# A change to a kernel

A Trainium2 kernel in Tile. Each change is traced through the code before it is run; then its result is given, and at the end why.

## The inputs

From the reference program:

~~~python
D_MODEL = 1024
BATCH = 1
SEQ = 256
DEPTH = 2
MEM_LEN = 256
CONV_WIDTH = 256
CONV_K = 3
RET_HEADS = 4
RET_QK_DIM = 64
RET_V_DIM = 128
RET_CHUNK = 128
RET_QK = RET_HEADS * RET_QK_DIM
RET_V = RET_HEADS * RET_V_DIM
ROPE_BASE = 10000.0
SG_GROUPS = 4
SG_GROUP_DIM = 64
SG_WIDTH = SG_GROUPS * SG_GROUP_DIM
SG_CHUNK = 128
N_BRANCH = 3
XA_HEADS = 4
XA_HEAD_DIM = D_MODEL // XA_HEADS
D_FF = -(-8 * D_MODEL // (3 * 256)) * 256
EPS = 1e-6
IN_WIDTHS = (CONV_WIDTH, CONV_WIDTH, CONV_WIDTH,
             RET_QK, RET_QK, RET_V, RET_V,
             2 * SG_WIDTH,
             N_BRANCH * D_MODEL)
IN_COLS = int(sum(IN_WIDTHS))
IN_SPLITS = [int(s) for s in np.cumsum(IN_WIDTHS)[:-1]]
kernel_name = "hybrid_conv_retention_sgu_xattn_block"
_drawn_inputs = setup_inputs
def setup_inputs(seed: int = 0) -> dict:
    key = jax.random.key(seed)
    ks = jax.random.split(key, 32)
    L = DEPTH
    f32 = jnp.float32
    def w(k, shape, fan_in):
        return jax.random.normal(k, shape, f32) * (fan_in ** -0.5)
    def gain(k, shape):
        return 1.0 + 0.02 * jax.random.normal(k, shape, f32)
    return {
        "x": jax.random.normal(ks[0], (BATCH, SEQ, D_MODEL), f32),
        "mem": jax.random.normal(ks[1], (BATCH, MEM_LEN, D_MODEL), f32),
        "norm_mix": gain(ks[2], (L, D_MODEL)),
        "w_in": w(ks[3], (L, D_MODEL, IN_COLS), D_MODEL),
        "conv_w": 0.5 * jax.random.normal(ks[4], (L, CONV_K, CONV_WIDTH), f32),
        "w_a_out": w(ks[5], (L, CONV_WIDTH, D_MODEL), CONV_WIDTH),
        "ret_gn": gain(ks[6], (L, RET_V)),
        "w_b_out": w(ks[7], (L, RET_V, D_MODEL), RET_V),
        "sg_ln": gain(ks[8], (L, SG_WIDTH)),
        "sg_w": w(ks[9], (L, SG_GROUPS, SG_CHUNK, SG_CHUNK), SG_CHUNK),
        "sg_b": 1.0 + 0.1 * jax.random.normal(ks[10], (L, SG_GROUPS, SG_CHUNK), f32),
        "w_c_out": w(ks[11], (L, SG_WIDTH, D_MODEL), SG_WIDTH),
        "w_o": w(ks[12], (L, D_MODEL, D_MODEL), D_MODEL),
        "norm_xa": gain(ks[13], (L, D_MODEL)),
        "norm_mem": gain(ks[14], (L, D_MODEL)),
        "xa_q": w(ks[15], (L, D_MODEL, D_MODEL), D_MODEL),
        "xa_k": w(ks[16], (L, D_MODEL, D_MODEL), D_MODEL),
        "xa_v": w(ks[17], (L, D_MODEL, D_MODEL), D_MODEL),
        "xa_o": w(ks[18], (L, D_MODEL, D_MODEL), D_MODEL),
        "norm_ffn": gain(ks[19], (L, D_MODEL)),
        "w1": w(ks[20], (L, D_MODEL, D_FF), D_MODEL),
        "w3": w(ks[21], (L, D_MODEL, D_FF), D_MODEL),
        "w2": w(ks[22], (L, D_FF, D_MODEL), D_FF),
        "final_norm": gain(ks[23], (D_MODEL,)),
    }
def setup_inputs(seed=0):
    import zlib
    import numpy as np
    out = dict(_drawn_inputs(seed))
    spreads = {}
    factors = {'ret_gn': 6.311,
     'sg_ln': 8.0,
     'norm_xa': 8.0,
     'norm_mem': 8.0,
     'norm_ffn': 3.065,
     'final_norm': 2.906}
    for name, (base, spread) in spreads.items():
        noise = np.random.default_rng([zlib.crc32(name.encode()), seed]).standard_normal(out[name].shape)
        drawn = base * np.exp(spread * noise) if base else spread * noise
        out[name] = __import__('jax').numpy.asarray(drawn.astype(out[name].dtype))
    for name, factor in factors.items():
        out[name] = (out[name] * factor).astype(out[name].dtype)
    return out
~~~

## The kernel

This version passes the check below. Lines that stand in the diff are not repeated here, as marked.

~~~python
import math
from contextlib import ExitStack
import numpy as np
import concourse.bass as bass
import concourse.tile as tile
from concourse import mybir
from concourse.masks import make_identity
from concourse._compat import with_exitstack
F32 = mybir.dt.float32
F32R = mybir.dt.float32r
AF = mybir.ActivationFunctionType
ALU = mybir.AluOpType
AX = mybir.AxisListType
P = 128
D = 1024
S = 256
L = 2
KT = D // P
# ... lines 19 to 28 stand in the diff
    nc = tc.nc
    V, A, G, T = nc.vector, nc.scalar, nc.gpsimd, nc.tensor
    const = ctx.enter_context(tc.tile_pool(name="const", bufs=1))
# ... lines 32 to 38 stand in the diff
    def f32(t):
        return t.bitcast(F32)
# ... lines 41 to 88 stand in the diff
        else:
# ... lines 90 to 213 stand in the diff
            r = slice(64 * (h % 2), 64 * (h % 2) + 64)
            hp = h // 2
            T.matmul(ps[:, 0:256], qkT[r, 1, hp, 0:P], qkT[r, 0, hp, :], start=True, stop=True)
# ... lines 217 to 238 stand in the diff
        su = mb[:, 10].rearrange("p (b d) -> p b d", b=2)
# ... lines 240 to 253 stand in the diff
        rs8 = wrk.tile([P, 8], F32, tag="rs8", name="rs8")
        os_ = []
        for b in range(2):
            ps = pss.tile([P, 512], F32, tag="sm", name=f"o{l}_{b}")
            os_.append(ps)
            for h in range(4):
                hs = slice(h * P, (h + 1) * P)
                T.matmul(ps[:, hs], scT[:, h, b * P:(b + 1) * P], vs[:, 0, hs], start=True, stop=(b == 0))
                if b:
                    T.matmul(ps[:, hs], scT[:, h, 256:384], vs[:, 1, hs], start=False, stop=True)
            for h in range(4):
                V.bn_stats(st8[:, 4 * b + h], ps[:, h * P:(h + 1) * P])
                V.bn_aggr(mv8[:, 4 * b + h], st8[:, 4 * b + h])
        A.activation(rs8, mv8[:, :, 1], AF.Sqrt, bias=eps)
        V.reciprocal(rs8, rs8)
        for b in range(2):
            for h in range(4):
                i = 4 * b + h
                V.tensor_scalar(rr[:, b, h], os_[b][:, h * P:(h + 1) * P], mv8[:, i, 0:1], rs8[:, i:i + 1],
# ... lines 273 to 353 stand in the diff
            pp = wrk.tile([P, 2, S], F32, tag="pp", name="pp", bufs=2)
            sm = wrk.tile([P, 2], F32, tag="sm2", name="sm2", bufs=4)
            for b in range(2):
                A.activation(pp[:, b], ps[:, b], AF.Exp, bias=mx[:, b:b + 1], scale=rs[:, 0, b:b + 1],
                             accum_out=sm[:, b:b + 1])
# ... lines 359 to 410 stand in the diff
    inv = f(10000.0) ** (-np.arange(half, dtype=f) / f(half))
    ang = (np.arange(S, dtype=f)[:, None] * inv[None, :]).astype(f).astype(np.float64)
    c, s = np.cos(ang), np.sin(ang)
    cs = np.stack([np.concatenate([c, c], 1), np.concatenate([-s, s], 1)], 1).astype(f)
    cs = cs.reshape(2, P, 2, 64).transpose(1, 0, 2, 3)
    lg = np.log(1.0 - np.exp2(-5.0 - np.arange(4)))
    m, cc = np.arange(P)[:, None], np.arange(S)[None, :]
    d = np.where(cc >= m, np.exp(lg[:, None, None] * np.maximum(cc - m, 0)), 0.0) * 0.125
    dec = d.transpose(1, 0, 2).astype(f)
    tril = (np.arange(P)[None, :] >= np.arange(P)[:, None]).astype(f)
    return np.ascontiguousarray(cs), np.ascontiguousarray(dec), tril
def _rows(w, width):
    k, n = w.shape
    return w.reshape(k // P, P, n // width, width).transpose(1, 2, 0, 3).reshape(P, -1)
# ... lines 425 to 440 stand in the diff
    import concourse.bacc as _bacc
    from concourse.bass_utils import run_bass_kernel_spmd as _run
    x = {n: np.asarray(v) for n, v in inputs.items()}
    cs, dec, tril = _tables()
    par = [_cols(x[n]) for n in ("norm_mix", "norm_xa", "norm_mem", "norm_ffn", "ret_gn")]
    par.append(_cols(x["conv_w"].reshape(L, -1)))
    par.append(x["sg_b"].transpose(2, 0, 1))
    par = np.concatenate(par, 2)
    par = np.concatenate([par, np.zeros((P, L, NPAR - par.shape[2]), np.float32)], 2)
    tok = lambda t: t[0].T.reshape(KT, P, S).transpose(1, 0, 2)
    arrays = {
        "ws": np.concatenate([_stream(x, l) for l in range(L)], 0),
        "xT": tok(x["x"]),
        "memT": tok(x["mem"]),
        "par": par,
        "gfin": x["final_norm"].reshape(KT, P).T,
        "cs": cs,
        "dec": dec,
        "tril": tril,
        "wsT": x["sg_w"].transpose(3, 0, 1, 2),
        "sgg": x["sg_ln"],
    }
    arrays = {n: np.ascontiguousarray(v) for n, v in arrays.items()}
    nc = _bacc.Bacc("TRN2", target_bir_lowering=False, num_devices=1)
    aps = {n: nc.dram_tensor(f"in_{n}", v.shape, mybir.dt.from_np(v.dtype), kind="ExternalInput").ap()
           for n, v in arrays.items()}
    out = nc.dram_tensor("out_0", (P, KT, S), F32, kind="ExternalOutput").ap()
    with tile.TileContext(nc) as tc:
        decoder_trunk(tc, aps, out)
    r = _run(nc, [{f"in_{n}": v for n, v in arrays.items()}], core_ids=[0])
    o = r.results[0]["out_0"]
    return np.ascontiguousarray(o.transpose(1, 0, 2).reshape(D, S).T).reshape(1, S, D)
~~~

## The check

Each version is built for the chip and then run in the instruction-level simulator with its race detector on. The run must end, and the outputs must be finite and agree with the reference within bounds. A version can fail by a data race, a semaphore race, a deadlock, NaN or inf, wrong values, a read of memory that it has not written, or a refusal by the build. The simulator fills memory that was never written with NaN and refuses most reads of bytes that still belong to an earlier tile. Tile gives a tile its slot at its first write; tiles of one tag take their slots in the order in which the code first writes them, while other ready work may be reordered; a deadlock over slots is found when the kernel is built.

## Change 1, to the kernel above

~~~diff
--- before.py
+++ after.py
@@ -19,10 +19,10 @@
 FF = 2816
 FT = FF // P
 EPS = 1e-6
-RAWW = 1024
 TW = 1024
 LAYER_COLS = 163840
 NPAR = 48
+WARM = 10
 IN = dict(ax=0, ac=256, ab=512, q=768, k=1024, v=1280, g=1792, z=2304, gates=2816)
 @with_exitstack
 def decoder_trunk(ctx: ExitStack, tc: tile.TileContext, a, out):
@@ -32,7 +32,7 @@
     res = ctx.enter_context(tc.tile_pool(name="res", bufs=1))
     wts = ctx.enter_context(tc.tile_pool(name="wts", bufs=3))
     wrk = ctx.enter_context(tc.tile_pool(name="wrk", bufs=2))
-    psm = ctx.enter_context(tc.tile_pool(name="psm", bufs=4, space=bass.MemoryType.PSUM))
+    psm = ctx.enter_context(tc.tile_pool(name="psm", bufs=2, space=bass.MemoryType.PSUM))
     pss = ctx.enter_context(tc.tile_pool(name="pss", bufs=4, space=bass.MemoryType.PSUM))
     def tt(e, o, x, y, op):
         e.tensor_tensor(o, x, y, op=op)
@@ -41,48 +41,65 @@
     def mid(t, n):
         return t.unsqueeze(1).broadcast_to([t.shape[0], n, t.shape[1]])
     ws = a["ws"]
-    state = dict(pos=0, hi=None, lo=None, raw=None)
+    state = dict(pos=0, hi=None, lo=None)
+    later = []
     def weights(cols):
         pos = state["pos"]
-        if pos % RAWW == 0:
-            state["raw"] = wts.tile([P, RAWW], F32, tag="raw", name=f"raw{pos}", bufs=5)
-            nc.sync.dma_start(state["raw"], ws[pos // RAWW])
         if pos % TW == 0:
-            r = state["raw"][:, pos % RAWW: pos % RAWW + TW]
+            raw = wts.tile([P, TW], F32, tag="raw", name=f"raw{pos}", bufs=5)
+            nc.sync.dma_start(raw, ws[pos // TW])
+            if pos >= 4 * TW and later:
+                later.pop(0)()
             state["hi"] = wts.tile([P, TW], F32R, tag="hi", name=f"hi{pos}", bufs=4)
             state["lo"] = wts.tile([P, TW], F32R, tag="lo", name=f"lo{pos}", bufs=4)
-            A.activation(state["hi"], r, AF.Copy)
-            tt(V, state["lo"], r, f32(state["hi"]), ALU.subtract)
+            A.activation(state["hi"], raw, AF.Copy)
+            tt(V, state["lo"], raw, f32(state["hi"]), ALU.subtract)
         o = pos % TW
         state["pos"] = pos + cols
         return state["hi"][:, o:o + cols], state["lo"][:, o:o + cols]
-    def acc_T(rows, xh, xl, k, first, last):
-        wh, wl = weights(2 * P * len(rows))
-        for b, ps in enumerate(rows):
-            for i in range(2):
-                n = 2 * b + i
-                w1, w2 = wh[:, n * P:(n + 1) * P], wl[:, n * P:(n + 1) * P]
-                st = first and i == 0
-                sp = last and i == 1
-                T.matmul(ps[:, i], w1, xh, start=st, stop=False, skip_group_check=True)
-                T.matmul(ps[:, i], w1, xl, start=False, stop=False, skip_group_check=True)
-                T.matmul(ps[:, i], w2, xh, start=False, stop=sp, skip_group_check=True)
-    def chunk_T(xh, xl, kt, width, name):
-        rows = [psm.tile([P, 2, S], F32, tag="mm", name=f"{name}{b}") for b in range(width // 256)]
+    def chunk_T(xs, kt, name, n=2):
+        ps = psm.tile([P, 2, 2, S], F32, tag="mm", name=name)
         for k in range(kt):
-            acc_T(rows, xh[:, k], xl[:, k], k, k == 0, k == kt - 1)
-        return rows
-    def chunk_N(xh, xl, name):
-        rows = [psm.tile([P, 512], F32, tag="mm", name=f"{name}{b}") for b in range(2)]
+            wh, wl = weights(n * P)
+            x = xs(k)
+            for i in range(n):
+                c = slice(i * P, (i + 1) * P)
+                T.matmul(ps[:, i].rearrange("p t s -> p (t s)"), wh[:, c], x.rearrange("p t s -> p (t s)"),
+                         start=(k == 0), stop=False, skip_group_check=True)
+                T.matmul(ps[:, i, 1], wl[:, c], x[:, 0], start=False, stop=(k == kt - 1), skip_group_check=True)
+        return ps
+    def chunk_N(xs, name):
+        ps = psm.tile([P, 2, 512], F32, tag="mm", name=name)
         for k in range(KT):
             wh, wl = weights(512)
-            for b, ps in enumerate(rows):
+            x = xs(k)
+            for b in range(2):
                 sl = slice(b * P, (b + 1) * P)
-                T.matmul(ps, xh[:, k, sl], wh, start=(k == 0), stop=False)
-                T.matmul(ps, xl[:, k, sl], wh, start=False, stop=False)
-                T.matmul(ps, xh[:, k, sl], wl, start=False, stop=(k == KT - 1))
-        return rows
-    def split(hi, lo, x, scale=None):
+                T.matmul(ps[:, b], x[:, 0, sl], wh, start=(k == 0), stop=False)
+                T.matmul(ps[:, b], x[:, 1, sl], wh, start=False, stop=False)
+                T.matmul(ps[:, b], x[:, 0, sl], wl, start=False, stop=(k == KT - 1))
+        return ps
+    def chunk_y(xs, kt, name):
+        ps = pss.tile([P, 2, S], F32, tag="sm", name=name)
+        for k in range(kt):
+            wh, wl = weights(256)
+            x = xs(k)
+            for i in range(2):
+                c = slice(i * P, (i + 1) * P)
+                T.matmul(ps[:, i], wh[:, c], x[:, 0], start=(k == 0 and i == 0), stop=False, skip_group_check=True)
+                T.matmul(ps[:, i], wh[:, c], x[:, 1], start=False, stop=False, skip_group_check=True)
+                T.matmul(ps[:, i], wl[:, c], x[:, 0], start=False, stop=(k == kt - 1 and i == 1),
+                         skip_group_check=True)
+        return ps
+    def of(t, k0=0):
+        return lambda k: t[:, k0 + k]
+    def summed(ps, n=2, bufs=4):
+        t = wrk.tile([P, 2, S], F32, tag="ev", name="ev", bufs=bufs)[:, 0:n]
+        A.activation(t, ps[:, 0:n, 1], AF.Copy)
+        tt(V, t, ps[:, 0:n, 0], t, ALU.add)
+        return t
+    def split(hl, x, scale=None):
+        hi, lo = (hl[:, 0], hl[:, 1]) if len(hl.shape) == 3 else (hl[:, :, 0], hl[:, :, 1])
         if scale is None:
             A.activation(hi, x, AF.Copy)
             tt(V, lo, x, f32(hi), ALU.subtract)
@@ -90,124 +107,126 @@
             A.activation(hi, x, AF.Copy, scale=scale)
             V.scalar_tensor_tensor(lo, x, scale, f32(hi), ALU.mult, ALU.subtract)
     xT = res.tile([P, KT, S], F32, name="xT")
+    xs = res.tile([P, KT, 2, S], F32R, name="xs")
     par = const.tile([P, L, NPAR], F32, name="par")
-    gfin = const.tile([P, KT], F32, name="gfin")
     A.dma_start(par, a["par"])
     for j in range(4):
-        A.dma_start(xT[:, 2 * j:2 * j + 2], a["xT"][:, 2 * j:2 * j + 2])
+        (nc.sync if j < 1 else A).dma_start(xT[:, 2 * j:2 * j + 2], a["xT"][:, 2 * j:2 * j + 2])
+    ones = const.tile([P, P], F32, name="ones")
+    V.memset(ones, 1.0)
+    eps = const.tile([P, 1], F32, name="eps")
+    V.memset(eps, EPS)
+    warm = pss.tile([P, 512], F32, tag="sm", name="warm")
+    for i in range(WARM):
+        T.matmul(warm[:, 0:P], ones, ones, start=(i == 0), stop=(i == WARM - 1))
+    ident = const.tile([P, P], F32, name="ident")
+    make_identity(nc, ident)
     cs = const.tile([P, 2, 2, 64], F32, name="cs")
     dec = const.tile([P, 4, S], F32, name="dec")
     tril = const.tile([P, P], F32, name="tril")
     sgg = const.tile([P, L, 256], F32, name="sgg")
-    G.dma_start(cs, a["cs"])
-    G.dma_start(dec, a["dec"])
-    G.dma_start(tril, a["tril"])
-    G.dma_start(sgg, a["sgg"].partition_broadcast(P))
-    G.dma_start(gfin, a["gfin"])
-    ident = const.tile([P, P], F32, name="ident")
-    make_identity(nc, ident)
-    ones = const.tile([P, P], F32, name="ones")
-    V.memset(ones, 1.0)
-    eps = const.tile([P, 1], F32, name="eps")
-    V.memset(eps, EPS)
+    gfin = const.tile([P, KT], F32, name="gfin")
+    for t, n in ((cs, "cs"), (dec, "dec"), (tril, "tril"), (gfin, "gfin")):
+        later.append(lambda t=t, n=n: nc.sync.dma_start(t, a[n]))
+    later.append(lambda: nc.sync.dma_start(sgg, a["sgg"].partition_broadcast(P)))
     def param(l, name):
         o, n = dict(g_mix=(0, 8), g_xa=(8, 8), g_mem=(16, 8), g_ffn=(24, 8), gn=(32, 4),
                     conv=(36, 6), sgb=(42, 4))[name]
         return par[:, l, o:o + n]
     def add_squares(acc, x, first):
+        sq = wrk.tile([P, 2, S], F32, tag="sq", name="sq", bufs=2)
+        tt(G, sq, x, x, ALU.mult)
         if first:
-            tt(G, acc, x, x, ALU.mult)
+            tt(G, acc, sq[:, 0], sq[:, 1], ALU.add)
         else:
-            sq = wrk.tile([P, 2, S], F32, tag="sq", name="sq", bufs=1)
-            tt(G, sq, x, x, ALU.mult)
-            tt(G, acc, acc, sq, ALU.add)
-    def rstd_rows(acc, name, rb=None):
+            for i in range(2):
+                tt(G, acc, acc, sq[:, i], ALU.add)
+    def rstd_rows(accs, name, rb=None):
         ps = pss.tile([P, 512], F32, tag="sm", name=f"{name}_ps")
-        for i in range(2):
-            T.matmul(ps[:, :S], ones, acc[:, i], start=(i == 0), stop=(i == 1))
+        for i, acc in enumerate(accs):
+            T.matmul(ps[:, :S], ones, acc, start=(i == 0), stop=(i == len(accs) - 1))
         if rb is None:
             rb = wrk.tile([P, S], F32, tag="rb", name=name, bufs=2)
         A.activation(rb, ps[:, :S], AF.Sqrt, scale=1.0 / D, bias=eps)
         V.reciprocal(rb, rb)
         return rb
-    def rstd_cols(acc, name):
-        ps = pss.tile([P, 512], F32, tag="sm", name=f"{name}_ps")
-        for b in range(2):
-            for i in range(2):
-                T.matmul(ps[:, b:b + 1], acc[:, i, b * P:(b + 1) * P], ones[:, 0:1],
-                         start=(i == 0), stop=(i == 1))
+    def columns(rb, name):
+        ps = pss.tile([P, 2, P], F32, tag="sm", name=f"{name}_ps")
+        for b in range(2):
+            T.transpose(ps[:, b], rb[:, b * P:(b + 1) * P], ident)
         rn = wrk.tile([P, 2], F32, tag="rn", name=name, bufs=2)
-        A.activation(rn, ps[:, 0:2], AF.Sqrt, scale=1.0 / D, bias=eps)
-        V.reciprocal(rn, rn)
+        V.tensor_copy(rn, ps[:, :, 0])
         return rn
-    xh = res.tile([P, KT, S], F32R, name="xh")
-    xl = res.tile([P, KT, S], F32R, name="xl")
     def prepare(j, acc, gain):
         for n in (2 * j, 2 * j + 1):
-            split(xh[:, n], xl[:, n], xT[:, n], gain[:, n:n + 1])
+            split(xs[:, n], xT[:, n], gain[:, n:n + 1])
         add_squares(acc, xT[:, 2 * j:2 * j + 2], j == 0)
     def new_acc(name):
-        return wrk.tile([P, 2, S], F32, tag="acc", name=name, bufs=2)
-    def residual(rows, c, acc, gain, scale=None):
-        for b, ps in enumerate(rows):
-            j = 2 * c + b
-            x = xT[:, 2 * j:2 * j + 2]
-            if scale is None:
-                tt(V, x, ps, x, ALU.add)
-            else:
-                t = wrk.tile([P, 2, S], F32, tag="ev", name="xt", bufs=4)
-                tt(V, t, ps, mid(scale, 2), ALU.mult)
-                tt(V, x, t, x, ALU.add)
-            if gain is not None:
-                prepare(j, acc, gain)
-            else:
-                add_squares(acc, x, j == 0)
-    def transposes(src, nf, name):
-        outs = []
-        for f in range(0, nf, 2):
-            ps = pss.tile([P, 2, S], F32, tag="sm", name=f"{name}{f}")
-            for i in range(2):
-                for b in range(2):
-                    T.transpose(ps[:, i, b * P:(b + 1) * P], src[:, b, (f + i) * P:(f + i + 1) * P], ident)
-            outs.append(ps)
-        return outs
+        return wrk.tile([P, S], F32, tag="acc", name=name, bufs=2)
+    def residual(ps, j, scale=None):
+        x = xT[:, 2 * j:2 * j + 2]
+        t = summed(ps)
+        if scale is not None:
+            tt(V, t, t, mid(scale, 2), ALU.mult)
+        tt(V, x, t, x, ALU.add)
+    def transposes(src, f, name):
+        ps = pss.tile([P, 2, S], F32, tag="sm", name=f"{name}{f}")
+        for i in range(2):
+            for b in range(2):
+                T.transpose(ps[:, i, b * P:(b + 1) * P], src[:, b, (f + i) * P:(f + i + 1) * P], ident)
+        return ps
     acc = new_acc("acc0")
     for j in range(4):
         prepare(j, acc, param(0, "g_mix"))
-    macc = new_acc("macc")
-    for j in range(4):
-        m2 = wrk.tile([P, 2, S], F32, tag="ev", name="m2", bufs=4)
-        G.dma_start(m2, a["memT"][:, 2 * j:2 * j + 2])
-        add_squares(macc, m2, j == 0)
     rm = const.tile([P, S], F32, name="rm")
-    rstd_rows(macc, "rm", rm)
     for l in range(L):
-        rb = rstd_rows(acc, f"rb_mix{l}")
-        rn = rstd_cols(acc, f"rn_mix{l}")
+        mb = wrk.tile([P, 11, 512], F32, tag="B", name=f"mixb{l}", bufs=1)
+        mm_ = wrk.tile([P, 8, 512], F32, tag="M", name=f"mixm{l}", bufs=1)
+        mo = wrk.tile([P, 8, 2, S], F32R, tag="op", name=f"mo{l}", bufs=2)
+        def pair(x):
+            return x.rearrange("p b (h d) -> p b h d", h=8)
+        qk = chunk_N(of(xs), f"qk{l}")
+        rb = rstd_rows([acc], f"rb_mix{l}")
+        rn = columns(rb, f"rn_mix{l}")
         r2 = wrk.tile([P, S], F32, tag="r2", name=f"r2{l}", bufs=1)
         tt(G, r2, rb, rb, ALU.mult)
-        wm = wrk.tile([P, 4, P], F32, tag="wm", name="wm", bufs=1)
-        G.dma_start(wm, a["wsT"][:, l])
-        tt(G, wm, wm, mid(tril, 4), ALU.mult)
-        mb = wrk.tile([P, 11, 512], F32, tag="B", name=f"mixb{l}", bufs=1)
-        mm_ = wrk.tile([P, 8, 512], F32, tag="M", name=f"mixm{l}", bufs=1)
-        def pair(x):
-            return x.rearrange("p b (h d) -> p b h d", h=8)
-        qk = chunk_N(xh, xl, f"qk{l}")
         t, ra, rbb = pair(mb[:, 0:2]), pair(mb[:, 2:4]), pair(mb[:, 4:6])
         for b in range(2):
-            A.activation(t[:, b].rearrange("p h d -> p (h d)"), qk[b], AF.Copy, scale=rn[:, b:b + 1])
+            A.activation(t[:, b].rearrange("p h d -> p (h d)"), qk[:, b], AF.Copy, scale=rn[:, b:b + 1])
             tt(G, ra[:, b], t[:, b], mid(cs[:, b, 0], 8), ALU.mult)
             tt(G, rbb[:, b, :, 0:32], t[:, b, :, 32:64], mid(cs[:, b, 1, 0:32], 8), ALU.mult)
             tt(G, rbb[:, b, :, 32:64], t[:, b, :, 0:32], mid(cs[:, b, 1, 32:64], 8), ALU.mult)
             tt(G, ra[:, b], ra[:, b], rbb[:, b], ALU.add)
-        vv = chunk_N(xh, xl, f"v{l}")
+        vv = chunk_N(of(xs), f"v{l}")
         vs = mm_[:, 0:2]
         for b in range(2):
-            A.activation(vs[:, b], vv[b], AF.Copy, scale=rn[:, b:b + 1])
+            A.activation(vs[:, b], vv[:, b], AF.Copy, scale=rn[:, b:b + 1])
+        zz = chunk_N(of(xs), f"z{l}")
+        zt = mb[:, 8:10]
+        for b in range(2):
+            A.activation(zt[:, b], zz[:, b], AF.Gelu_apprx_tanh, scale=rn[:, b:b + 1])
         qkT = mb[:, 6:8].rearrange("p i (f s) -> p i f s", f=2)
-        for i, ps in enumerate(transposes(ra.rearrange("p b h d -> p b (h d)"), 4, f"qkT{l}")):
-            A.activation(qkT[:, i], ps, AF.Copy)
+        for i in range(2):
+            A.activation(qkT[:, i], transposes(ra.rearrange("p b h d -> p b (h d)"), 2 * i, f"qkT{l}"), AF.Copy)
+        wm = wrk.tile([P, 4, P], F32, tag="wm", name="wm", bufs=1)
+        G.dma_start(wm, a["wsT"][:, l])
+        tt(G, wm, wm, mid(tril, 4), ALU.mult)
+        st6 = wrk.tile([P, 2, 6], F32, tag="st6", name="st6")
+        mv2 = wrk.tile([P, 2, 2], F32, tag="mv2", name="mv2")
+        for b in range(2):
+            V.bn_stats(st6[:, b], zt[:, b, 256:512])
+            V.bn_aggr(mv2[:, b], st6[:, b])
+        rs2 = wrk.tile([P, 2], F32, tag="rs2", name="rs2")
+        A.activation(rs2, mv2[:, :, 1], AF.Sqrt, bias=eps)
+        V.reciprocal(rs2, rs2)
+        vn = mm_[:, 7].rearrange("p (b d) -> p b d", b=2)
+        for b in range(2):
+            V.tensor_scalar(vn[:, b], zt[:, b, 256:512], mv2[:, b, 0:1], rs2[:, b:b + 1], ALU.subtract, ALU.mult)
+        tt(G, vn, vn, mid(sgg[:, l], 2), ALU.mult)
+        gg = chunk_N(of(xs), f"g{l}")
+        sg = mm_[:, 5:7]
+        for b in range(2):
+            A.activation(sg[:, b], gg[:, b], AF.Silu, scale=rn[:, b:b + 1])
         scT = mm_[:, 2:5].rearrange("p i s -> p (i s)").rearrange("p (h s) -> p h s", h=4)
         for h in range(4):
             ps = pss.tile([P, 512], F32, tag="sm", name=f"sc{l}_{h}")
@@ -217,22 +236,7 @@
             T.matmul(ps[:, 256:384], qkT[r, 1, hp, P:S], qkT[r, 0, hp, P:S], start=True, stop=True)
             tt(V, scT[:, h, 0:256], ps[:, 0:256], dec[:, h], ALU.mult)
             tt(V, scT[:, h, 256:384], ps[:, 256:384], dec[:, h, 0:P], ALU.mult)
-        zz = chunk_N(xh, xl, f"z{l}")
-        zt = mb[:, 8:10]
-        for b in range(2):
-            A.activation(zt[:, b], zz[b], AF.Gelu_apprx_tanh, scale=rn[:, b:b + 1])
-        st6 = wrk.tile([P, 2, 6], F32, tag="st6", name="st6")
-        mv2 = wrk.tile([P, 2, 2], F32, tag="mv2", name="mv2")
-        for b in range(2):
-            V.bn_stats(st6[:, b], zt[:, b, 256:512])
-            V.bn_aggr(mv2[:, b], st6[:, b])
-        rs2 = wrk.tile([P, 2], F32, tag="rs2", name="rs2")
-        A.activation(rs2, mv2[:, :, 1], AF.Sqrt, bias=eps)
-        V.reciprocal(rs2, rs2)
-        vn = mm_[:, 7].rearrange("p (b d) -> p b d", b=2)
-        for b in range(2):
-            V.tensor_scalar(vn[:, b], zt[:, b, 256:512], mv2[:, b, 0:1], rs2[:, b:b + 1], ALU.subtract, ALU.mult)
-        tt(G, vn, vn, mid(sgg[:, l], 2), ALU.mult)
+        tx = summed(chunk_T(of(xs), KT, f"ax{l}"))
         vm = pss.tile([P, 4, 2, 64], F32, tag="sm", name=f"vm{l}")
         for g in range(4):
             T.matmul(vm[:, g], wm[:, g], vn[:, :, g * 64:(g + 1) * 64], start=True, stop=True)
@@ -240,14 +244,17 @@
         for g in range(4):
             sl = slice(g * 64, (g + 1) * 64)
             V.scalar_tensor_tensor(su[:, :, sl], vm[:, g], param(l, "sgb")[:, g:g + 1], zt[:, :, sl], ALU.add, ALU.mult)
-        oph = wrk.tile([P, 8, S], F32R, tag="oph", name=f"moh{l}", bufs=2)
-        opl = wrk.tile([P, 8, S], F32R, tag="opl", name=f"mol{l}", bufs=2)
-        (ps,) = transposes(su, 2, f"suT{l}")
-        split(oph[:, 6:8], opl[:, 6:8], ps)
-        gg = chunk_N(xh, xl, f"g{l}")
-        sg = mm_[:, 5:7]
-        for b in range(2):
-            A.activation(sg[:, b], gg[b], AF.Silu, scale=rn[:, b:b + 1])
+        zp = wrk.tile([P, 2, S + 2], F32, tag="zp", name="zp", bufs=1)
+        G.memset(zp[:, :, 0:2], 0.0)
+        tt(G, tx, tx, mid(r2, 2), ALU.mult)
+        tc_ = summed(chunk_T(of(xs), KT, f"ac{l}"))
+        tt(G, zp[:, :, 2:], tc_, tx, ALU.mult)
+        yc = mb[:, 5].rearrange("p (i s) -> p i s", i=2)
+        cw = param(l, "conv")
+        for i in range(2):
+            V.tensor_scalar_mul(yc[:, i], zp[:, i, 2:], cw[:, 4 + i:5 + i])
+            V.scalar_tensor_tensor(yc[:, i], zp[:, i, 1:S + 1], cw[:, 2 + i:3 + i], yc[:, i], ALU.mult, ALU.add)
+            V.scalar_tensor_tensor(yc[:, i], zp[:, i, 0:S], cw[:, i:i + 1], yc[:, i], ALU.mult, ALU.add)
         rr = mb[:, 0:2].rearrange("p b (h d) -> p b h d", h=4)
         st8 = wrk.tile([P, 8, 6], F32, tag="st8", name="st8")
         mv8 = wrk.tile([P, 8, 2], F32, tag="mv8", name="mv8")
@@ -273,81 +280,72 @@
                                 ALU.subtract, ALU.mult)
             rv = rr[:, b].rearrange("p h d -> p (h d)")
             tt(G, rv, rv, sg[:, b], ALU.mult)
-        for i, ps in enumerate(transposes(rr.rearrange("p b h d -> p b (h d)"), 4, f"rT{l}")):
-            for j in range(2):
-                f = 2 * i + j
-                split(oph[:, 2 + f], opl[:, 2 + f], ps[:, j], param(l, "gn")[:, f:f + 1])
-        pax, pac = chunk_T(xh, xl, KT, 512, f"axc{l}")
-        tx = mb[:, 4].rearrange("p (i s) -> p i s", i=2)
-        tt(V, tx, pax, mid(r2, 2), ALU.mult)
-        zp = wrk.tile([P, 2, S + 2], F32, tag="zp", name="zp", bufs=1)
-        G.memset(zp[:, :, 0:2], 0.0)
-        tt(V, zp[:, :, 2:], pac, tx, ALU.mult)
-        yc = mb[:, 5].rearrange("p (i s) -> p i s", i=2)
-        cw = param(l, "conv")
-        for i in range(2):
-            V.tensor_scalar_mul(yc[:, i], zp[:, i, 2:], cw[:, 4 + i:5 + i])
-            V.scalar_tensor_tensor(yc[:, i], zp[:, i, 1:S + 1], cw[:, 2 + i:3 + i], yc[:, i], ALU.mult, ALU.add)
-            V.scalar_tensor_tensor(yc[:, i], zp[:, i, 0:S], cw[:, i:i + 1], yc[:, i], ALU.mult, ALU.add)
-        (pab,) = chunk_T(xh, xl, KT, 256, f"ab{l}")
-        tb = tx
-        tt(V, tb, pab, mid(rb, 2), ALU.mult)
+        tb = summed(chunk_T(of(xs), KT, f"ab{l}"))
+        tt(G, tb, tb, mid(rb, 2), ALU.mult)
         tt(G, yc, yc, tb, ALU.mult)
-        split(oph[:, 0:2], opl[:, 0:2], yc)
+        split(mo[:, 0:2], yc)
+        split(mo[:, 6:8], transposes(su, 0, f"suT{l}"))
         gs = wrk.tile([P, 24, S], F32, tag="A", name=f"gs{l}", bufs=1)
-        for c in range(6):
-            for b, ps in enumerate(chunk_T(xh, xl, KT, 512, f"gt{l}_{c}")):
-                n = 4 * c + 2 * b
-                tt(V, gs[:, n:n + 2], ps, mid(rb, 2), ALU.mult)
-                A.activation(gs[:, n:n + 2], gs[:, n:n + 2], AF.Sigmoid)
-        mgh = wrk.tile([P, 8, S], F32R, tag="oph", name=f"mgh{l}", bufs=2)
-        mgl = wrk.tile([P, 8, S], F32R, tag="opl", name=f"mgl{l}", bufs=2)
+        for c in range(12):
+            t = summed(chunk_T(of(xs), KT, f"gt{l}_{c}"))
+            tt(V, t, t, mid(rb, 2), ALU.mult)
+            A.activation(gs[:, 2 * c:2 * c + 2], t, AF.Sigmoid)
+            if c == 1:
+                for i in range(2):
+                    ps = transposes(rr.rearrange("p b h d -> p b (h d)"), 2 * i, f"rT{l}")
+                    for j in range(2):
+                        f = 2 * i + j
+                        split(mo[:, 2 + f], ps[:, j], param(l, "gn")[:, f:f + 1])
+        if l == 0:
+            macc = new_acc("macc")
+            for j in range(4):
+                m2 = wrk.tile([P, 2, S], F32, tag="ev", name="m2", bufs=4)
+                nc.sync.dma_start(m2, a["memT"][:, 2 * j:2 * j + 2])
+                add_squares(macc, m2, j == 0)
+            rstd_rows([macc], "rm", rm)
+        mg = wrk.tile([P, 8, 2, S], F32R, tag="op", name=f"mg{l}", bufs=2)
         for c in range(4):
             ev = []
             for br, (k0, kn) in enumerate(((0, 2), (2, 4), (6, 2))):
-                (ps,) = chunk_T(oph[:, k0:k0 + kn], opl[:, k0:k0 + kn], kn, 256, f"y{l}_{c}_{br}")
+                ps = chunk_y(of(mo, k0), kn, f"y{l}_{c}_{br}")
                 e = wrk.tile([P, 2, S], F32, tag="ev", name="ye", bufs=4)
                 tt(V, e, ps, gs[:, 8 * br + 2 * c: 8 * br + 2 * c + 2], ALU.mult)
                 ev.append(e)
-            tt(V, ev[0], ev[0], ev[1], ALU.add)
+            tt(G, ev[0], ev[0], ev[1], ALU.add)
             tt(V, ev[0], ev[0], ev[2], ALU.add)
-            split(mgh[:, 2 * c:2 * c + 2], mgl[:, 2 * c:2 * c + 2], ev[0])
-        acc = new_acc(f"acc_xa{l}")
-        for c in range(2):
-            residual(chunk_T(mgh, mgl, KT, 512, f"wo{l}_{c}"), c, acc, param(l, "g_xa"))
-        mmt = wrk.tile([P, 2, KT, S], F32R, tag="M", name=f"mmt{l}", bufs=1)
-        mmh, mml = mmt[:, 0], mmt[:, 1]
+            split(mg[:, 2 * c:2 * c + 2], ev[0])
+        mmt = wrk.tile([P, KT, 2, S], F32R, tag="M", name=f"mmt{l}", bufs=1)
         for j in range(4):
             m2 = wrk.tile([P, 2, S], F32, tag="ev", name="m2", bufs=4)
-            G.dma_start(m2, a["memT"][:, 2 * j:2 * j + 2])
+            nc.sync.dma_start(m2, a["memT"][:, 2 * j:2 * j + 2])
             tt(G, m2, m2, mid(rm, 2), ALU.mult)
             for n in range(2):
-                split(mmh[:, 2 * j + n], mml[:, 2 * j + n], m2[:, n], param(l, "g_mem")[:, 2 * j + n:2 * j + n + 1])
-        qh = wrk.tile([P, 8, S], F32R, tag="oph", name=f"qh{l}", bufs=2)
-        ql = wrk.tile([P, 8, S], F32R, tag="opl", name=f"ql{l}", bufs=2)
-        for c in range(2):
-            for b, ps in enumerate(chunk_T(xh, xl, KT, 512, f"q{l}_{c}")):
-                n = 4 * c + 2 * b
-                split(qh[:, n:n + 2], ql[:, n:n + 2], ps)
-        rn = rstd_cols(acc, f"rn_xa{l}")
-        rs = wrk.tile([P, 2, 2], F32, tag="rs", name=f"rs{l}", bufs=1)
-        V.tensor_scalar_mul(rs[:, 0], rn, 1.0 / 16.0)
-        V.tensor_scalar_mul(rs[:, 1], rn, -1.0 / 16.0)
-        kv = wrk.tile([P, 16, S], F32R, tag="A", name=f"kT{l}", bufs=1)
-        kh, kl = kv[:, 0:8], kv[:, 8:16]
-        for c in range(2):
-            for b, ps in enumerate(chunk_T(mmh, mml, KT, 512, f"k{l}_{c}")):
-                n = 4 * c + 2 * b
-                split(kh[:, n:n + 2], kl[:, n:n + 2], ps)
+                split(mmt[:, 2 * j + n], m2[:, n], param(l, "g_mem")[:, 2 * j + n:2 * j + n + 1])
+        acc = new_acc(f"acc_xa{l}")
+        for j in range(4):
+            residual(chunk_T(of(mg), KT, f"wo{l}_{j}"), j)
+            prepare(j, acc, param(l, "g_xa"))
+        kv = wrk.tile([P, 8, 2, S], F32R, tag="A", name=f"kT{l}", bufs=1)
+        for j in range(4):
+            split(kv[:, 2 * j:2 * j + 2], summed(chunk_T(of(mmt), KT, f"k{l}_{j}")))
+        qx = wrk.tile([P, 8, 2, S], F32R, tag="op", name=f"qx{l}", bufs=2)
+        for j in range(4):
+            split(qx[:, 2 * j:2 * j + 2], summed(chunk_T(of(xs), KT, f"q{l}_{j}")))
+            if j == 0:
+                rn = columns(rstd_rows([acc], f"rb_xa{l}"), f"rn_xa{l}")
+                rs = wrk.tile([P, 2, 2], F32, tag="rs", name=f"rs{l}", bufs=1)
+                V.tensor_scalar_mul(rs[:, 0], rn, 1.0 / 16.0)
+                V.tensor_scalar_mul(rs[:, 1], rn, -1.0 / 16.0)
+        pt = wrk.tile([P, 8, 2, S], F32R, tag="op", name=f"pt{l}", bufs=2)
         def scores(h):
             ps = pss.tile([P, 2, S], F32, tag="sm", name=f"s{l}_{h}")
             for b in range(2):
                 sl = slice(b * P, (b + 1) * P)
                 for d in range(2):
                     n = 2 * h + d
-                    T.matmul(ps[:, b], qh[:, n, sl], kh[:, n], start=(d == 0), stop=False)
-                    T.matmul(ps[:, b], ql[:, n, sl], kh[:, n], start=False, stop=False)
-                    T.matmul(ps[:, b], qh[:, n, sl], kl[:, n], start=False, stop=(d == 1))
+                    T.matmul(ps[:, b], qx[:, n, 0, sl], kv[:, n, 0], start=(d == 0), stop=False)
+                    T.matmul(ps[:, b], qx[:, n, 1, sl], kv[:, n, 0], start=False, stop=False)
+                    T.matmul(ps[:, b], qx[:, n, 0, sl], kv[:, n, 1], start=False, stop=(d == 1))
             mx = wrk.tile([P, 2], F32, tag="mx", name="mx", bufs=4)
             V.reduce_max(mx, ps, axis=AX.X)
             tt(V, mx, mx, rs[:, 1], ALU.mult)
@@ -359,52 +357,74 @@
             V.reciprocal(sm, sm)
             for b in range(2):
                 V.tensor_scalar_mul(pp[:, b], pp[:, b], sm[:, b:b + 1])
-            (ps2,) = transposes(pp, 2, f"pT{l}_{h}")
-            split(pth[:, 2 * h:2 * h + 2], ptl[:, 2 * h:2 * h + 2], ps2)
-        pth = wrk.tile([P, 8, S], F32R, tag="oph", name=f"pth{l}", bufs=2)
-        ptl = wrk.tile([P, 8, S], F32R, tag="opl", name=f"ptl{l}", bufs=2)
-        for h in range(4):
-            scores(h)
+            return pp
+        def turned(h, pp):
+            split(pt[:, 2 * h:2 * h + 2], transposes(pp, 0, f"pT{l}_{h}"))
         vt = wrk.tile([P, 2, 2, D], F32R, tag="B", name=f"vt{l}", bufs=1)
-        vh, vl = vt[:, 0], vt[:, 1]
         for c in range(2):
-            for b, ps in enumerate(chunk_N(mmh, mml, f"xv{l}_{c}")):
-                sl = slice(512 * c, 512 * c + 512)
-                split(vh[:, b, sl], vl[:, b, sl], ps)
-        oh = wrk.tile([P, 8, S], F32R, tag="oph", name=f"oh{l}", bufs=2)
-        ol = wrk.tile([P, 8, S], F32R, tag="opl", name=f"ol{l}", bufs=2)
+            pps = [scores(2 * c), scores(2 * c + 1)]
+            ps = chunk_N(of(mmt), f"xv{l}_{c}")
+            for b in range(2):
+                split(vt[:, b, :, 512 * c:512 * c + 512], ps[:, b])
+            for i in range(2):
+                turned(2 * c + i, pps[i])
+        ox = wrk.tile([P, 8, 2, S], F32R, tag="op", name=f"ox{l}", bufs=2)
         for h in range(4):
             ps = pss.tile([P, 2, S], F32, tag="sm", name=f"av{l}_{h}")
             for d in range(2):
                 ns = slice((2 * h + d) * P, (2 * h + d + 1) * P)
                 for b in range(2):
                     m = 2 * h + b
-                    T.matmul(ps[:, d], vh[:, b, ns], pth[:, m], start=(b == 0), stop=False)
-                    T.matmul(ps[:, d], vh[:, b, ns], ptl[:, m], start=False, stop=False)
-                    T.matmul(ps[:, d], vl[:, b, ns], pth[:, m], start=False, stop=(b == 1))
-            split(oh[:, 2 * h:2 * h + 2], ol[:, 2 * h:2 * h + 2], ps)
+                    T.matmul(ps[:, d], vt[:, b, 0, ns], pt[:, m, 0], start=(b == 0), stop=False)
+                    T.matmul(ps[:, d], vt[:, b, 0, ns], pt[:, m, 1], start=False, stop=False)
+                    T.matmul(ps[:, d], vt[:, b, 1, ns], pt[:, m, 0], start=False, stop=(b == 1))
+            split(ox[:, 2 * h:2 * h + 2], ps)
         acc = new_acc(f"acc_ffn{l}")
-        for c in range(2):
-            residual(chunk_T(oh, ol, KT, 512, f"xo{l}_{c}"), c, acc, param(l, "g_ffn"))
-        rb = rstd_rows(acc, f"rb_ffn{l}")
-        ah = wrk.tile([P, FT, S], F32R, tag="A", name=f"ah{l}", bufs=1)
-        al = wrk.tile([P, FT, S], F32R, tag="B", name=f"al{l}", bufs=1)
-        for c in range(FT // 2):
-            p1, p3 = chunk_T(xh, xl, KT, 512, f"f{l}_{c}")
-            t1 = wrk.tile([P, 2, S], F32, tag="ev", name="t1", bufs=4)
-            tt(V, t1, p1, mid(rb, 2), ALU.mult)
-            A.activation(t1, t1, AF.Silu)
-            tt(V, t1, p3, t1, ALU.mult)
-            split(ah[:, 2 * c:2 * c + 2], al[:, 2 * c:2 * c + 2], t1)
+        for j in range(4):
+            residual(chunk_T(of(ox), KT, f"xo{l}_{j}"), j)
+            prepare(j, acc, param(l, "g_ffn"))
+        half = FT // 2
+        a2 = [wrk.tile([P, half, 2, S], F32R, tag=t, name=f"a{t}{l}", bufs=1) for t in ("A", "B")]
+        def hidden(k):
+            return a2[k // half][:, k % half]
+        for c in range(FT):
+            ps = chunk_T(of(xs), KT, f"f{l}_{c}")
+            if c == 0:
+                rb = rstd_rows([acc], f"rb_ffn{l}")
+            t = summed(ps)
+            tt(V, t[:, 0], t[:, 0], rb, ALU.mult)
+            A.activation(t[:, 0], t[:, 0], AF.Silu)
+            tt(G, t[:, 0], t[:, 0], t[:, 1], ALU.mult)
+            split(hidden(c), t[:, 0])
         acc = new_acc(f"acc_out{l}")
-        for c in range(2):
-            rows = chunk_T(ah, al, FT, 512, f"w2{l}_{c}")
-            residual(rows, c, acc, param(l + 1, "g_mix") if l + 1 < L else None, rb)
-    rb = rstd_rows(acc, "rb_fin")
-    for n in range(KT):
-        V.scalar_tensor_tensor(xT[:, n], xT[:, n], gfin[:, n:n + 1], rb, ALU.mult, ALU.mult)
-        if n % 2:
-            nc.sync.dma_start(out[:, n - 1:n + 1], xT[:, n - 1:n + 1])
+        if l + 1 < L:
+            for j in range(4):
+                residual(chunk_T(hidden, FT, f"w2{l}_{j}"), j, rb)
+                prepare(j, acc, param(l + 1, "g_mix"))
+    for j in range(3):
+        residual(chunk_T(hidden, FT, f"w2_{j}"), j, rb)
+        add_squares(acc, xT[:, 2 * j:2 * j + 2], j == 0)
+    lastsq = wrk.tile([P, 2, S], F32, tag="sq", name="lastsq", bufs=2)
+    for n in (6, 7):
+        t = summed(chunk_T(hidden, FT, f"w2_{n}", 1), 1)[:, 0]
+        tt(V, t, t, rb, ALU.mult)
+        tt(V, xT[:, n], t, xT[:, n], ALU.add)
+        A.activation(lastsq[:, n - 6], xT[:, n], AF.Square)
+        if n == 6:
+            tt(G, acc, acc, lastsq[:, 0], ALU.add)
+            for m in range(7):
+                V.tensor_scalar_mul(xT[:, m], xT[:, m], gfin[:, m:m + 1])
+    rf = rstd_rows([acc, lastsq[:, 1]], "rb_fin")
+    tt(V, xT[:, 0:2], xT[:, 0:2], mid(rf, 2), ALU.mult)
+    tt(G, xT[:, 2], xT[:, 2], rf, ALU.mult)
+    tt(G, xT[:, 3], xT[:, 3], rf, ALU.mult)
+    nc.sync.dma_start(out[:, 0:2], xT[:, 0:2])
+    tt(V, xT[:, 4:6], xT[:, 4:6], mid(rf, 2), ALU.mult)
+    A.dma_start(out[:, 4:6], xT[:, 4:6])
+    tt(V, xT[:, 6], xT[:, 6], rf, ALU.mult)
+    V.scalar_tensor_tensor(xT[:, 7], xT[:, 7], gfin[:, 7:8], rf, ALU.mult, ALU.mult)
+    nc.sync.dma_start(out[:, 6:8], xT[:, 6:8])
+    A.dma_start(out[:, 2:4], xT[:, 2:4])
 def _tables():
     f = np.float32
     half = 32
@@ -425,16 +445,18 @@
 def _stream(x, l):
     w = x["w_in"][l]
     c = lambda n, m: w[:, IN[n]:IN[n] + m]
-    parts = [_rows(c("q", 512), 512), _rows(c("v", 512), 512), _rows(c("z", 512), 512), _rows(c("g", 512), 512),
-             _rows(c("ax", 512), 512), _rows(c("ab", 256), 256), _rows(c("gates", 3 * D), 512)]
+    parts = [_rows(c(n, 512), 512) for n in ("q", "v", "z", "g")]
+    parts += [_rows(c(n, 256), 256) for n in ("ax", "ac", "ab")] + [_rows(c("gates", 3 * D), 256)]
     br = [_rows(x[n][l], 256).reshape(P, 4, -1) for n in ("w_a_out", "w_b_out", "w_c_out")]
     parts.append(np.concatenate(br, 2).reshape(P, -1))
-    parts += [_rows(x[n][l], 512) for n in ("w_o", "xa_q", "xa_k", "xa_v", "xa_o")]
-    w13 = np.stack([_rows(x[n][l], 256).reshape(P, FT // 2, KT, 256) for n in ("w1", "w3")], 3)
-    parts += [w13.reshape(P, -1), _rows(x["w2"][l], 512)]
+    parts += [_rows(x[n][l], m) for n, m in (("w_o", 256), ("xa_k", 256), ("xa_q", 256), ("xa_v", 512), ("xa_o", 256))]
+    w13 = np.stack([_rows(x[n][l], P).reshape(P, FT, KT, P) for n in ("w1", "w3")], 3)
+    parts.append(w13.reshape(P, -1))
+    w2 = x["w2"][l]
+    parts += [_rows(w2, 256)] if l + 1 < L else [_rows(w2[:, :768], 256), _rows(w2[:, 768:], P)]
     s = np.concatenate(parts, 1)
     assert s.shape[1] == LAYER_COLS, s.shape
-    return s.reshape(P, -1, RAWW).transpose(1, 0, 2)
+    return s.reshape(P, -1, TW).transpose(1, 0, 2)
 def _cols(v):
     return v.reshape(L, -1, P).transpose(2, 0, 1)
 def kernel(**inputs):
~~~

### Trace

1. The diff, in order.
 - Constants: `RAWW` goes and `WARM = 10` comes. `psm` falls to 2 bufs.
 - `weights`: one raw tile per `TW`, plus a `later` list of deferred loads.
 - `chunk_T`, `chunk_N`: one two-bank `mm` tile each. `chunk_y` uses one `sm` bank. `summed` and `split` are new or reshaped.
 - Setup: `xs` replaces `xh`/`xl`. The loads of `cs`, `dec`, `tril`, `gfin`, `sgg` move into `later`. Warm matmuls are added.
 - `add_squares`, `rstd_rows`, `columns`, `residual` use an `acc` of [P, S].
 - Mix phase: order becomes qk, v, z, g, ax, ac, ab, gates. `mo`/`mg` use tag `op`.
 - Cross attention: k before q, scores in pairs, `vt` laid out per block. FFN: `a2` in tags A and B.
 - Tail: last two columns tiles singly, output DMAs on two queues.
 - `_stream`: new part order and widths.

2. PSUM space. `ps = psm.tile([P, 2, 2, S], F32, tag="mm")` is 2*2*256*4 = 4096 bytes, two banks. With 2 bufs that is 4 banks, and `pss` takes 4 more, each tile at most 2048 bytes. The total is 8, the number the Trainium skill's PSUM page gives. It fits.

3. PSUM accumulation in `chunk_T`. For i=0 and i=1, `ps[:, i]` is one separate bank. At k=0 the 512-column matmul has `start=True` and overwrites the whole bank. The next matmul adds `wl` times `x[:, 0]` onto `ps[:, i, 1]`. Later k add to both halves. Half 0 holds wh·xh and half 1 holds wh·xl + wl·xh, and `summed` adds them. In `chunk_y` both i share a bank; only `k == 0 and i == 0` starts, so i=1 finds clear bits and overwrites, as the PSUM page states for disjoint columns. Both sums are correct.

4. Operand legality. `summed` has one PSUM input on the Vector engine: `tt(V, t, ps[:, 0:n, 0], t, ALU.add)`. Gpsimd operations take `sq`, `tc_`, `tx`, `tb`, `t[:, 0]`, all SBUF tiles. `split` on PSUM data uses Scalar and Vector only. Closed.

5. SBUF space. Const: par 384, ones 512, eps 32, ident 512, cs 1024, dec 4096, tril 512, sgg 2048, gfin 32, rm 1024, in all 10176. Res: 8192 + 16384 = 24576. Wts: 20480 + 16384 + 16384 = 53248. Wrk: op 32768, A 24576, B 22528, M 16384, ev 8192, sq 4096, acc 2048, rb 2048, r2 1024, wm 2048, zp 2080, pp 4096, in all 121888, and about 1184 in small tiles. The sum is 211072 bytes, below about 208 KiB. The removed pairs had the same sizes: `acc` 4096 + `sq` 2048 became 2048 + 4096. It fits.

6. Weight stream. Code order is q, v, z, g (512 wide), ax, ac, ab, gates (256), y, wo, k, q, xv, xo, f, w2. `_stream` has q, v, z, g, ax, ac, ab, gates, branches, w_o, xa_k, xa_q, xa_v, xa_o, w13, w2. For f, each k takes 256 columns: 128 of w1 and 128 of w3, which `np.stack(..., 3)` on (P, FT, KT, P) gives. In the last layer w2 has three passes of 256 and two of 128, matching `chunk_T(hidden, FT, f"w2_{n}", 1)`. Every 512-wide part starts at a multiple of 1024, so no slice crosses a tile. Match.

7. Deferred loads: who writes `cs`, and before which read? The only writer is the closure in `later`: `later.append(lambda t=t, n=n: nc.sync.dma_start(t, a[n]))`, with `cs` first in the list. It runs only in `weights`, under `if pos >= 4 * TW and later: later.pop(0)()`, and only where `pos % TW == 0`.
 - `pos` starts at 0. Nothing before the layer loop calls `weights`: `prepare`, `rstd_rows` and the warm matmuls do not.
 - First call: `qk = chunk_N(of(xs), f"qk{l}")`. It runs k = 0..7, each with `weights(512)`: pos = 0, 512, 1024, ..., 3584. Tiles are opened at 0, 1024, 2048, 3072. The test against 4096 is false each time. After k=7, pos is 4096 but no call has seen it.
 - Next: `rb`, `rn`, `r2`, then `tt(G, ra[:, b], t[:, b], mid(cs[:, b, 0], 8), ALU.mult)` for b=0, and the two `rbb` lines that read `cs[:, b, 1, ...]`.
 - Only then `vv = chunk_N(of(xs), f"v{l}")`, whose k=0 call has pos 4096 and pops the `cs` load.

8. Can the later load still serve the earlier read? Tile takes dependencies from the order of the code, so the DMA at pos 4096 is a write after these reads. It cannot be a producer for them. Moreover a tile gets its slot at its first write, and `cs` has had none when the Gpsimd line reads it. No other line fills `cs`; the old `G.dma_start(cs, a["cs"])` is removed. The read in layer 0 has no written bytes behind it on any schedule.

9. The remaining deferred tiles. `dec` is popped at 5120, `tril` at 6144, `gfin` at 7168, all in the v chunk; `sgg` at 8192, the first z call. `tril` is read with `wm` after zz, `sgg` after zz, `dec` after the g chunk, `gfin` at the end. All these are written first. Only `cs` is late, by one chunk.

10. Slot order. Tag `op` with 2 slots: `mo`, `mg`, `qx`, `pt`, `ox`. `qx` needs `mo` freed by the y chunks, `pt` needs `mg` freed by wo, `ox` needs `qx` freed by the scores; all come earlier in the code. Tag A goes gs, kv, a2; B goes mixb, vt, a2; M goes mixm, mmt; each previous tile's last reader precedes. Tag `ev` has 4 slots and the most held at once is three in the y loop. No cycle appears.

11. Tail. `lastsq[:, 0]` enters `acc` and `lastsq[:, 1]` goes to `rstd_rows` as the second operand. Tiles 0 to 6 get `gfin` once through `for m in range(7)` and tile 7 through the `scalar_tensor_tensor`. All eight are multiplied by `rf` before their output DMA. Correct.

12. Weighing. Arithmetic, stream order, banks and space hold. The fault of steps 7 and 8 is certain and is met in the first rotation of layer 0: `cs` is read before any write. NaN would be the downstream symptom if such a read were let through, but the unwritten read itself comes first. The forecast is a read of memory never written.

Verdict before the run: it reads memory that it has not written, or goes out of bounds (chance of passing: 3 in 100).

### Result

The version read memory that it had not written, or went out of bounds.

~~~text
RuntimeError: Attempt to read data for sbuf tensor cs_101 (id: 12) accessed memory that's uninitialized
~~~

## Trying a fix

Steps 7 and 8 found this: `cs_101` in the message is the tile `cs`, whose deferred load opens only at 4096. The load has to precede the rotation, so the threshold must admit 3072, which the q/k chunk reaches; the other loads keep their order.

~~~diff
--- before.py
+++ after.py
@@ -49,5 +49,5 @@
             raw = wts.tile([P, TW], F32, tag="raw", name=f"raw{pos}", bufs=5)
             nc.sync.dma_start(raw, ws[pos // TW])
-            if pos >= 4 * TW and later:
+            if pos >= 3 * TW and later:
                 later.pop(0)()
             state["hi"] = wts.tile([P, TW], F32R, tag="hi", name=f"hi{pos}", bufs=4)
~~~

The call with k = 6 of the q/k chunk has pos 3072 and now issues the `cs` load, ahead of the rotation in code order, so Tile makes the reads wait for it. `dec`, `tril`, `gfin` and `sgg` follow at 4096, 5120, 6144 and 7168, all before their readers. No tile or byte is added. What remains is a fault that the early stop hid, in the values or in a later race; the layouts and stream order recounted match. Chance of passing: 90 in 100.

The patched version passed the check.

The pass confirms that all five deferred loads now precede their readers in code order, and the values agree in the simulator (the patched version was not run on a chip). The patch cures the fault and keeps the deferral. It gives up one raw tile's delay for each deferred load. A load of `cs` placed before the layer loop, outside `later`, would also serve, but would take `cs` out of the deferral.

## Why change 1 failed

The rule that decides comes from the check's terms: memory must be written before it is read. Tile takes dependencies from the order of the code, so a write that stands later in the code cannot serve an earlier read. Before the change `G.dma_start(cs, a["cs"])` stood ahead of the layer loop and protected the same reads.

A chip would be harmed too (not run): by the code, layer 0 would rotate q and k with whatever bytes SBUF held.

The trace in hindsight. The forecast was right, and by the true cause. Step 7 decided it by counting the positions of the `qk` chunk, and step 8 rightly ruled out the later load as a producer. Step 1 is wrong in one line, which decides nothing: of the four functions that it names, only `add_squares` and `rstd_rows` take an `acc` of [P, S]; `columns(rb, name)` and `residual(ps, j, scale=None)` take none, while `prepare` does. Recounted: SBUF comes to 10176 + 24576 + 53248 + 121888 + 1184 = 211072 bytes; in the failing version the pops fall at 4096, 5120, 6144, 7168 and 8192; the `xv` part starts at 79872, a multiple of 1024.

The failing run settles the `cs` doubt. The pass of the patched version, which differs by the threshold alone, supports the closures on banks, space, stream order, slots and the tail in the simulator.

To carry over. When the only write of a tile is deferred into a callback, check that the code runs the callback before the tile's first reader. Where a stream position drives the callback, list the positions that the stream reaches before that reader and check that the load is issued at one of them. A threshold equal to the end of a chunk fires only in the next chunk.
